# A change to a kernel

A Trainium2 kernel in raw Bass. Each change is traced through the code before it is run; then its result is given, and at the end why.

## The inputs

From the reference program:

~~~python
D_MODEL = 1024
BATCH = 1
SEQ = 512
DEPTH = 2
DEC_BATCH = 8
DEC_SEQ = 8
PAST_LEN = 4096
PAGE_SIZE = 128
D_PLE = 256
D_FF = 2816
D_HALF = D_MODEL // 2
H_A = 4
DK_A = D_HALF // H_A
DV_A = D_HALF // H_A
H_B = 4
DK_B = D_HALF // 2 // H_B
DV_B = D_HALF // H_B
GLA_RANK = 16
GLA_GATE_NORM = 16.0
H_C = 4
DK_C = D_MODEL // H_C
DV_C = 2 * D_MODEL // H_C
ROPE_THETA = 10000.0
CHUNK = 64
EPS = 1e-6
N_AB_LAYERS = (DEPTH + 1) // 2
N_RET_LAYERS = DEPTH // 2
AB_SIZES = (H_A * DK_A, H_A * DK_A, H_A * DV_A, H_A * DV_A,
            H_B * DK_B, H_B * DK_B, H_B * DV_B, GLA_RANK, H_B * DV_B)
RET_SIZES = (H_C * DK_C, H_C * DK_C, H_C * DV_C, H_C * DV_C)
kernel_name = "hgrn2_gla_retnet_macaron_step"
F32 = jnp.float32
_drawn_inputs = setup_inputs
def setup_inputs(seed: int = 0) -> dict:
    key = jax.random.key(seed)
    ks = iter(jax.random.split(key, 40))
    def nrm(shape, scale):
        return jax.random.normal(next(ks), shape, F32) * scale
    def gain(shape):
        return 1.0 + nrm(shape, 0.02)
    d_ab_in = sum(AB_SIZES)
    d_ret_in = sum(RET_SIZES)
    return {
        "x_prompt": nrm((BATCH, SEQ, D_MODEL), 1.0),
        "x_sample": nrm((DEC_BATCH, DEC_SEQ, D_MODEL), 1.0),
        "state_hgrn": nrm((N_AB_LAYERS, DEC_BATCH, H_A, DK_A, DV_A), 0.5),
        "state_gla": nrm((N_AB_LAYERS, DEC_BATCH, H_B, DK_B, DV_B), 0.5),
        "state_ret": nrm((N_RET_LAYERS, DEC_BATCH, H_C, DK_C, DV_C), 0.5),
        "p_prompt": nrm((DEPTH, BATCH, SEQ, D_PLE), 1.0),
        "p_sample": nrm((DEPTH, DEC_BATCH, DEC_SEQ, D_PLE), 1.0),
        "norm_ffn1": gain((DEPTH, D_MODEL)),
        "ffn1_w_in": nrm((DEPTH, D_MODEL, 2 * D_FF), D_MODEL ** -0.5),
        "ffn1_w_out": nrm((DEPTH, D_FF, D_MODEL), D_FF ** -0.5),
        "norm_mix": gain((DEPTH, D_MODEL)),
        "ab_w_in": nrm((N_AB_LAYERS, D_MODEL, d_ab_in), D_MODEL ** -0.5),
        "ab_w_gk2": nrm((N_AB_LAYERS, GLA_RANK, H_B * DK_B), GLA_RANK ** -0.5),
        "ab_b_gk": nrm((N_AB_LAYERS, H_B * DK_B), 0.1),
        "hgrn_lb_logits": nrm((N_AB_LAYERS + 1, H_A * DK_A), 0.5),
        "ab_gn_hgrn": gain((N_AB_LAYERS, DV_A)),
        "ab_gn_gla": gain((N_AB_LAYERS, DV_B)),
        "ab_w_out": nrm((N_AB_LAYERS, H_A * DV_A + H_B * DV_B, D_MODEL), D_MODEL ** -0.5),
        "ret_w_in": nrm((N_RET_LAYERS, D_MODEL, d_ret_in), D_MODEL ** -0.5),
        "ret_gn": gain((N_RET_LAYERS, DV_C)),
        "ret_w_out": nrm((N_RET_LAYERS, H_C * DV_C, D_MODEL), (H_C * DV_C) ** -0.5),
        "norm_ffn2": gain((DEPTH, D_MODEL)),
        "ffn2_w_in": nrm((DEPTH, D_MODEL, 2 * D_FF), D_MODEL ** -0.5),
        "ffn2_w_out": nrm((DEPTH, D_FF, D_MODEL), D_FF ** -0.5),
        "norm_ple": gain((DEPTH, D_MODEL)),
        "ple_w_gate": nrm((DEPTH, D_MODEL, D_MODEL), D_MODEL ** -0.5),
        "ple_w_proj": nrm((DEPTH, D_PLE, D_MODEL), D_PLE ** -0.5),
        "norm_final": gain((D_MODEL,)),
    }
def setup_inputs(seed=0):
    import zlib
    import numpy as np
    out = dict(_drawn_inputs(seed))
    spreads = {}
    factors = {'norm_ffn1': 3.616,
     'ab_gn_hgrn': 20.274,
     'ab_gn_gla': 20.114,
     'ret_gn': 61.032,
     'norm_ffn2': 5.853,
     'norm_ple': 64.0,
     'norm_final': 9.657}
    for name, (base, spread) in spreads.items():
        noise = np.random.default_rng([zlib.crc32(name.encode()), seed]).standard_normal(out[name].shape)
        drawn = base * np.exp(spread * noise) if base else spread * noise
        out[name] = __import__('jax').numpy.asarray(drawn.astype(out[name].dtype))
    for name, factor in factors.items():
        out[name] = (out[name] * factor).astype(out[name].dtype)
    return out
~~~

## The kernel

This version passes the check below. Parts that the changes do not touch are left out, as marked.

~~~python
import numpy as np
import concourse.bass as bass
import concourse.mybir as mybir
F32 = mybir.dt.float32
F32R = mybir.dt.float32r
I32 = mybir.dt.int32
ALU = mybir.AluOpType
ACT = mybir.ActivationFunctionType
P = 128
D = 1024
NB = D // P
TP, TS = 512, 64
T = TP + TS
TH = T // 2
NBAT, LS = 8, 8
# ... lines 16 to 40 left out
N_UNITS = NTILE - HEAD // 2 + 3 * NB // 2
def in_order(steps):
    at = {}
# ... lines 44 to 54 left out
LIFT_ORDER = in_order(((1, 3), (0, 2), (-1, 1), (0, 7), (-1, 5), (0, 4), (-1, 6)))
# ... lines 56 to 64 left out
def reached(order, w, q):
    f, k = divmod(w.v, N_UNITS)
    return f * len(order) + order[k, q]
H = 4
CH = TP // P
BATCHES = (0, 4, 1, 5, 2, 6, 3, 7)
# ... lines 71 to 79 left out
def early(eng, n):
    return n if isinstance(n, int) else eng.to_reg(n)
class Lin:
    def __init__(self, c, k=0, i=None, start=0):
        if i is None or isinstance(i, int):
            c, k = c + k * (i or 0), 0
        self.c, self.k, self.i, self.start = c, k, i, start
    def __add__(self, n):
        return Lin(self.c + n, self.k, self.i, self.start)
    def div(self, d):
        assert self.k % d == 0
        return Lin(self.c // d, self.k // d, self.i, self.start)
    def mod(self, d):
        assert self.k % d == 0
        return self.c % d
    def lowest(self):
        return self.c + self.k * self.start
    def value(self):
        return self.c if not self.k else self.i * self.k + self.c
FROM_ONE = ("taken0", "taken1", "o_done", "oss", "orms", "ot", "omixl", "kl", "turned_out",
            "hid_low", "rkv", "rmix", "rnew", "ratt", "rturned_out")
def count(name, n):
    n = n if isinstance(n, Lin) else Lin(n)
    assert n.lowest() >= 0 and (not n.k or n.lowest() > 0 or name in FROM_ONE), name
    return (n + 1 if name in FROM_ONE else n).value()
def two(ap):
    return ap.rearrange("p (a b) -> p a b", a=2)
def build(nc, d, out):
    at = [16512]
    def sb(name, cols, dt=F32, where=None):
        n = int(np.prod(cols)) * 4
        if where is None:
            where = at[0]
            at[0] = (where + n + 31) // 32 * 32
        return nc.alloc_sbuf_tensor_at(name, [P] + list(cols), dt, offset=where)
# ... lines 115 to 130 left out
    ones = sb("ones", [P])
# ... lines 132 to 142 left out
    spare = at[0] + 4 * T * 4
    hid = [sb("hid_high", [8, T], F32R), sb("hid_low", [8, T], F32R)]
    free = at[0]
    at[0] = free - 2 * 8 * T * 4
# ... lines 147 to 157 left out
    hb = sb("ff_hidden", [2, 4, TH], where=rms_at)
    highs = sb("ff_blocks_b", [21, TH], F32R, where=xh_at)
    snap_a = sb("ff_snap_a", [TH], where=xh_at + 21 * TH * 4)
    snap_z = sb("ff_snap_z", [TH], where=xh_at + 22 * TH * 4)
    snap_u = sb("ff_snap_u", [2, TH], where=xh_at + 23 * TH * 4)
    hsum = sb("ff_hidden_sums", [4, TH], where=xh_at + 25 * TH * 4)
# ... lines 164 to 167 left out
    def slot(unit, q, low):
        first = unit.n % 2
# ... lines 170 to 176 left out
    def bank(unit, q):
        b = XBANK if q == 2 else (ZBANK if q in (3, 5) else WBANK)[unit.v % 2]
        return ps[:, b, 0:TH]
    at[0] = free
# ... lines 181 to 186 left out
    at[0] = free
# ... lines 188 to 204 left out
    S0 = sb("S0", [NBAT, P])
    Sn = sb("Sn", [NBAT, P])
    vm = sb("vm", [2, NBAT, P])
# ... lines 208 to 214 left out
    at[0] = free
# ... lines 216 to 218 left out
    so = sb("so", [2, 4 * P], where=free + 2 * T * 4)
    kdm = sb("kdm", [4, 2 * P], where=sq_at)
# ... lines 221 to 227 left out
    qd = sb("qd", [2, TS + 32])
# ... lines 229 to 237 stand in the diff
    Ds = ctab[0:TS, TP:TP + TS]
# ... lines 239 to 247 left out
    def S(name):
        if name not in sems:
            sems[name] = nc.alloc_semaphore(name)
        return sems[name]
# ... lines 252 to 275 left out
    def landed(n):
        r, c = n.mod(NRAW), n.c
        halves = sum(1 for k in paired if k < c and k % NRAW == r)
        return f"landed{r}", count(f"landed{r}", Lin(16 * (c // NRAW + 1 - halves), 16 * n.k // NRAW, n.i))
# ... lines 280 to 287 left out
    def product_done(eng, w, q):
        eng.wait_ge(S("product"), reached(PE_ORDER, w, q))
    def lo_ready(eng, w, q):
        if q in (3, 4):
            eng.wait_ge(S("lo_made"), w.n + (2 if q == 3 else 1))
        else:
            eng.wait_ge(S("w_low"), reached(SPLIT_ORDER, w, q))
# ... lines 295 to 330 left out
    def ready_k(eng, ns, u, i):
        u = u + -2
        if ns == 1:
            eng.wait_ge(S("k_ready"), count("k_ready", Lin(1, 1, i, 1)))
        else:
            eng.wait_ge(S(f"taken{u.mod(2)}"), count(f"taken{u.mod(2)}", u.div(2) + 1))
    def ready_q(eng, ns, u, i):
        u = u + -2
        if ns == 1:
            eng.wait_ge(S("q_ready"), count("q_ready", Lin(1, 1, i, 1)))
# ... lines 341 to 348 left out
    def _(sp):
# ... lines 350 to 366 left out
        def unit_pieces(w, before):
# ... lines 368 to 374 left out
            sp.wait_ge(S("sum"), reached(SUM_ORDER, before, 3))
            half_piece(w, 0, 0)
            lo_ready(sp, before, 2)
            sp.wait_ge(S("sum"), reached(SUM_ORDER, before, 4))
# ... lines 379 to 402 left out
    def _(pe):
# ... lines 404 to 414 left out
        def unit(n, u, rhs, K, w0=0, before=None, between=None, ks=None):
# ... lines 416 to 419 left out
            if before is None and between is None:
                product(s, w0, rhs, K, slot).then_inc(S("unit"), 1)
                return
            for k in ks or range(K):
# ... lines 424 to 432 left out
                if k == K - 1:
                    last.then_inc(S("unit"), 1)
# ... lines 435 to 446 left out
        def gated_group(ns, n, u, i, pair, previous_norm, following=True):
# ... lines 448 to 489 left out
            def free_turn():
                reached = early(pe, count("turned_out", G("turned_out", turn[0])))
                pe.wait_ge(S("ones"), 1)
                pe.wait_ge(S("turned_out"), reached)
# ... lines 494 to 526 left out
            def outputs(s):
# ... lines 528 to 541 left out
                if s:
                    last.then_inc(S("own_tokens"), 1)
                    pe.wait_ge(S("own_tokens"), count("own_tokens", pair + 1))
# ... lines 545 to 571 left out
            def put_in(k):
                def run(q):
                    for step in between.get((k, q), ()):
                        step()
                return run
            for k in range(2 * ns + (2 if following else 0)):
                unit(n + k, u + k, xin, NB, between=put_in(k))
            if not following:
                for k in range(2 * ns, 2 * ns + 2):
                    unit(n + k, u + k, hin, NB, ks=range(NB - 2), between=put_in(k), before=mixed)
                    put_in(k)(3)
                head_norm(ns, i, pair, 1)
                for block in (NB - 2, NB - 1):
                    for k in range(2 * ns, 2 * ns + 2):
                        unit(n + k, u + k, hin, NB, ks=[block], before=mixed)
        def mixed(k):
            pe.wait_ge(S("omixl"), count("omixl", k + 1))
        def head_norm(ns, i, pair, s):
            pe.wait_ge(S("osq"), count("osq", group_count("osq", ns, i, pair, s + 1)))
            for a in range(2):
                last = nc.tensor.matmul(ps[:, 4 + a, 0:TH], lhsT=ones[:, :],
                                        rhs=hsq[max(s, 0)][:, a * TH:(a + 1) * TH], start=True, stop=True)
            last.then_inc(S("oss"), 1)
        def retention_head(n, u, i, before_last=False, last_head=False):
            R = lambda k, per: Lin(k, per, i)
            def turn_k(kk):
                pe.wait_ge(S("rturned_out"), count("rturned_out", R(kk, 6)))
                if kk == 0:
                    pe.wait_ge(S("rot_k0"), count("rot_k0", R(1, 1)))
                    pe.wait_ge(S("rot_k1"), count("rot_k1", R(1, 1)))
                for c in range(CH):
                    nc.tensor.transpose(ps[:, 7, c * P:(c + 1) * P], rk[:, kk, c * P:(c + 1) * P], ident[:, :])
                nc.tensor.transpose(ps[0:TS, 6, 0:P], rk[:, kk, TP:T], ident[:, :]).then_inc(S("rturned"), 1)
# ... lines 605 to 610 left out
            def scores(j):
# ... lines 612 to 615 left out
                for kk in range(2):
                    if j < 4:
                        last = nc.tensor.matmul(ps[:, 4 + j % 2, 0:TP - P * j], lhsT=rk[:, kk, P * j:P * j + P],
                                                rhs=rq[:, kk, P * j:TP], start=(kk == 0), stop=(kk == 1))
                    else:
                        last = nc.tensor.matmul(ps[0:TS, 6, 0:TS], lhsT=rk[:, kk, TP:T], rhs=rq[:, kk, TP:T],
                                                start=(kk == 0), stop=(kk == 1))
                last.then_inc(S("rscores"), 1)
# ... lines 624 to 634 left out
            def prompt_state(kk):
                pe.wait_ge(S("ro_out"), count("ro_out", R(3 + kk, 5)))
                for j in range(CH):
                    last = nc.tensor.matmul(ps[:, 4 + kk, :], lhsT=kd[:, j, kk * P:(kk + 1) * P], rhs=rvt[:, j, :],
                                            start=(j == 0), stop=(j == CH - 1))
                last.then_inc(S("rstate"), 1)
            def old_states(r):
                if r == 0:
                    pe.wait_ge(S("qd"), count("qd", R(1, 1)))
                    pe.wait_ge(S("qd_pad"), 1)
# ... lines 645 to 657 stand in the diff
                pe.wait_ge(S("rnew"), count("rnew", R(8, 16)))
                for vb in range(4):
                    nc.tensor.matmul(ps[:, 6, vb * TS:(vb + 1) * TS], lhsT=rvt[0:TS, CH, vb * P:(vb + 1) * P],
                                     rhs=ratts[0:TS, :], start=(vb == 0), stop=True, skip_group_check=True)
            def place_old(r):
                pe.wait_ge(S("sel_in"), 16)
                pe.wait_ge(S("rold_out"), count("rold_out", R(r + 1, 2)))
                for vb in range(4):
                    last = nc.tensor.matmul(ps[:, 6, vb * TS:(vb + 1) * TS], lhsT=so[:, r, vb * P:(vb + 1) * P],
                                            rhs=place[:, r, :], start=False, stop=(r == 1), skip_group_check=True)
                if r:
                    last.then_inc(S("ro_done"), 1)
            def new_states(q, kk):
                j = 2 * q + kk
                if j == 0:
                    pe.wait_ge(S("kdm"), count("kdm", R(1, 1)))
                    pe.wait_ge(S("ratt"), count("ratt", R(5, 5)))
                    pe.wait_ge(S("rold_out"), count("rold_out", R(1, 2)))
                elif j == 4:
                    pe.wait_ge(S("ro_out"), count("ro_out", R(5, 5)))
                    pe.wait_ge(S("rold_out"), count("rold_out", R(2, 2)))
                else:
                    pe.wait_ge(S("rnew"), count("rnew", R(2 * j, 16)))
                for a in range(2):
                    rows = slice(32 * a, 32 * a + 32)
                    last = nc.tensor.matmul(ps[:, 6 + a, :], lhsT=kdm[rows, q, kk * P:(kk + 1) * P],
                                            rhs=rvt[rows, CH, :], start=True, stop=True)
                last.then_inc(S("rkv"), 1)
            def mean():
                pe.wait_ge(S("ro_out"), count("ro_out", R(5, 5)))
                pe.wait_ge(S("rstate_out"), count("rstate_out", R(2, 2)))
                for vb in range(4):
                    for a in range(2):
                        last = nc.tensor.matmul(ps[:, 4 + a, 0:TH], lhsT=ones[:, :],
# ... lines 692 to 694 left out
            def variance(vb):
                if vb == 0:
                    pe.wait_ge(S("rcent"), count("rcent", R(4, 4)))
                pe.wait_ge(S("rsq"), count("rsq", R(vb + 1, 4)))
                for a in range(2):
                    last = nc.tensor.matmul(ps[:, 4 + a, 0:TH], lhsT=ones[:, :], rhs=sq[:, vb % 2, a * TH:(a + 1) * TH],
                                            start=(vb == 0), stop=(vb == 3))
                last.then_inc(S("rvar" if vb == 3 else "rsq_read"), 1)
            between = {
# ... lines 704 to 706 left out
                (3, 0): [lambda: scores(3)], (3, 2): [lambda: turn_v(2)],
                (4, 0): [lambda: outputs(0)], (4, 1): [lambda: turn_v(3)], (4, 2): [lambda: outputs(1)],
# ... lines 709 to 720 stand in the diff
                    for step in between.get((k, q), ()):
                        step()
                return run
            for k in range(8 if last_head else 12):
# ... lines 725 to 733 stand in the diff
                projection(n + 12, u + 12, ready=lambda k: R(k + 1, 4))
        def projection(n, u, ready=None, between={}):
            for m in range(NB):
# ... lines 737 to 739 left out
                unit(n + m // 2, u + m, hin, 4, w0=4 * (m % 2), before=wait if m == 0 and ready else None)
                for step in between.get(m, ()):
                    step()
        def pair_product(w, q, free, reached, ready=None):
            past(pe, free, reached)
# ... lines 745 to 771 left out
        def first_unit(norm, n, u, quarter=2):
# ... lines 773 to 775 left out
            unit(n, u, xin, NB, before=lambda k: pe.wait_ge(S("xl_made"), count("xl_made", NB * norm + k + 1)),
                 between=between)
        pe.wait_ge(S("ones"), count("ones", 1))
        for ph_ in phases:
            n, u, norm = Lin(ph_["n"]), Lin(ph_["u"]), ph_["norm"]
            if ph_["kind"] == "ffn":
                j0, units = ph_["j"], ph_["units"]
                first_unit(norm, n, u, quarter=3 if norm in (0, 4) else 2)
                for k in range(1, HEAD):
                    unit(n + k, u + k, xin, NB)
# ... lines 786 to 805 left out
                for m in range(NB):
                    unit(n + m // 2, u + m, lambda r, k: plain[r][:, k, :], TAIL, w0=TAIL * (m % 2),
# ... lines 808 to 851 left out
    def _(act):
        def split(n, used):
# ... lines 854 to 857 left out
            act.wait_ge(S("unit"), count("unit", used))
# ... lines 859 to 875 left out
        def gated_group(ns, n, u, i, pair, previous, following):
# ... lines 877 to 886 left out
            def step(k):
                split(n + (k + 2), u + (k + 1))
# ... lines 889 to 963 left out
        def ffn(norm, n, u, j0, units):
# ... lines 965 to 974 left out
            def source(w, q):
# ... lines 976 to 984 left out
                act.wait_ge(S("sum"), reached(SUM_ORDER, w, {7: 3, 5: 1, 6: 2, 3: 4}[q]))
                return half(w.n + 1, 0) if q == 7 else wsum[:, {5: 0, 6: 1, 3: 2}[q], :]
            def lift(w, q):
                c = slice(0, w.pairs * P)
                src = source(w, q)
                at = LIFT_ORDER[w.v % N_UNITS, q]
# ... lines 991 to 998 left out
            def high(w, q):
# ... lines 1000 to 1003 left out
                if w is units[0] and q == 2:
                    act.wait_ge(S("unit"), count("unit", u + (HEAD - 1)))
# ... lines 1006 to 1010 left out
            def silu(w, a):
                if a:
                    act.wait_ge(S("out2"), w.v + 1)
                else:
                    act.wait_ge(S("out3"), w.v + 1)
                nc.scalar.activation(fa[:, a, :], fa[:, a, :], ACT.Silu).then_inc(S(f"silu{a}"), 1)
# ... lines 1017 to 1060 left out
            for c in range(N_UNITS + 1):
                new, old, older, ahead = stage(units, c)
# ... lines 1063 to 1109 left out
                if ahead:
                    lift(ahead, 6)
                if closes(old):
                    silu(old, 0)
# ... lines 1114 to 1130 left out
        def retention_head(n, u, i, before_last=False, last_head=False):
            R = lambda k, per: Lin(k, per, i)
            o = 8 if last_head else 12
            def step(k):
                split(n + (k + 2), u + (k + 1 if k < o else o + 2 * (k - o + 1)))
# ... lines 1136 to 1141 left out
            def silu(gb):
                act.wait_ge(S(f"taken{(u + 4 + gb).mod(2)}"),
                            count(f"taken{(u + 4 + gb).mod(2)}", (u + 4 + gb).div(2) + 1))
                nc.scalar.activation(rg[:, gb, :], rv[:, gb % 2, :], ACT.Silu).then_inc(S("rgate"), 1)
# ... lines 1146 to 1149 left out
            for kk in range(2):
                if kk:
                    step(0)
                act.wait_ge(S("rturned"), count("rturned", R(1 + kk, 6)))
                for c in range(CH):
                    nc.scalar.activation(kd[:, c, kk * P:(kk + 1) * P], ps[:, 7, c * P:(c + 1) * P], ACT.Copy,
                                         scale=kdec[:, c:c + 1])
                nc.scalar.activation(kd[0:TS, CH, kk * P:(kk + 1) * P], ps[0:TS, 6, 0:P], ACT.Copy, scale=kdecs)\
                    .then_inc(S("rturned_out"), 1)
            step(1)
            turned_v(0)
            for k in range(2, 4):
                turned_v(k - 1)
                step(k)
            def old_out(r):
                act.wait_ge(S("rold"), count("rold", R(r + 1, 2)))
                nc.scalar.activation(so[:, r, :], ps[:, 7, :], ACT.Copy).then_inc(S("rold_out"), 1)
# ... lines 1167 to 1169 left out
            old_out(0)
            step(4)
            silu(0)
            output(2)
            output(3)
            step(5)
            silu(1)
# ... lines 1177 to 1190 stand in the diff
                if vb >= 2:
                    act.wait_ge(S("rsq_read"), count("rsq_read", R(vb - 1, 3)))
                nc.scalar.activation(sq[:, vb % 2, :], ro[:, vb, :], ACT.Square).then_inc(S("rsq"), 1)
            step(9)
            act.wait_ge(S("rvar"), count("rvar", R(1, 1)))
            nc.scalar.activation(two(rr), ps[:, 4:6, 0:TH], ACT.Sqrt, bias=eps, scale=1.0 / 512).then_inc(S("rrms"), 1)
# ... lines 1197 to 1202 stand in the diff
            if not last_head:
                step(10)
                step(11)
                for k in range(12, 12 if before_last else 16):
                    step(k)
# ... lines 1208 to 1211 left out
        split(Lin(0), 0)
        split(Lin(1), 0)
        for m in range(NB):
            norm_prep(0, m, lambda: act.wait_ge(S(f"x_in{m}"), count(f"x_in{m}", 16)))
        for ph_ in phases:
            n, u, norm = Lin(ph_["n"]), Lin(ph_["u"]), ph_["norm"]
# ... lines 1218 to 1227 left out
            elif ph_["kind"] == "ab":
# ... lines 1229 to 1237 left out
                with act.Fori(1, H - 1) as i:
                    gated_group(1, Lin(n.c, 4, i, 1), Lin(u.c, 4, i, 1), i, None,
# ... lines 1240 to 1253 left out
            elif ph_["kind"] == "ret":
                for k in range(4):
                    split(n + (k + 2), u + (k + 1))
                with act.Fori(0, H - 2) as i:
                    retention_head(Lin(n.c + 4, N_RET, i), Lin(u.c + 4, 12 + NB, i), i)
                retention_head(n + (4 + (H - 2) * N_RET), u + (4 + (H - 2) * (12 + NB)), H - 2, before_last=True)
                n, u = n + (H - 1) * N_RET, u + (4 + (H - 1) * (12 + NB) - NB)
                retention_head(n, u, H - 1, last_head=True)
# ... lines 1262 to 1282 left out
    def _(dve):
# ... lines 1284 to 1292 left out
        def scaled(dst, u):
            dve.wait_ge(S("unit"), count("unit", u + 1))
            nc.vector.tensor_tensor(two(dst), pair_of(u), two(rinv[:, :]), ALU.mult).then_inc(S(f"taken{u.mod(2)}"), 1)
        def add_to_x(m, u, scale):
            dve.wait_ge(S("unit"), count("unit", u + 1))
# ... lines 1298 to 1309 left out
        def gated_group(ns, n, u, i, pair, previous, following):
            G = lambda name, k: group_count(name, ns, i, pair, k)
            U = gU[:, :] if ns == 1 else decay[:, pair, :]
            def picked(lev):
                for s in range(ns):
                    j = lev * ns + s
                    reached = early(dve, count("scores", G("scores", j + 1)))
                    dve.wait_ge(S("masks_in"), 16)
                    dve.wait_ge(S("scores"), reached)
# ... lines 1319 to 1359 left out
            def gated(s):
                dve.wait_ge(S("sig"), count("sig", G("sig", 4 if ns == 1 else s + 1)))
                nc.vector.tensor_tensor(gate[:, s, :], gate[:, s, :], s1[:, :], ALU.mult).then_inc(S("gate"), 1)
# ... lines 1363 to 1444 left out
            if following:
# ... lines 1446 to 1449 left out
                else:
                    dve.wait_ge(S("unit"), count("unit", u + (2 * ns + 2)))
# ... lines 1452 to 1454 left out
        def ffn(norm, n, u, j0, units):
            f = j0 // TAIL
            def head_scaled(dst, k):
                past(dve, "head_gated", HEAD // 2 * f + k // 2)
                dve.wait_ge(S("unit"), count("unit", u + (k + 1)))
# ... lines 1460 to 1480 left out
            def low(w, q):
                c = slice(0, w.pairs * P)
                if q in (1, 2):
                    dve.wait_ge(S("act_high"), reached(ACT_HIGH_ORDER, w, q))
                else:
                    dve.wait_ge(S("pool_high"), reached(POOL_HIGH_ORDER, w, q))
                if w is units[0] and q in (1, 5, 6):
                    src = {1: half(w.n, 0), 5: wsum[:, 0, :], 6: wsum[:, 1, :]}[q]
                else:
# ... lines 1490 to 1492 left out
                    else:
                        dve.wait_ge(S("lifted"), reached(SPLIT_ORDER, w, q) - 3 * (f + 1))
# ... lines 1495 to 1557 left out
            def hidden_sum(j, t):
# ... lines 1559 to 1568 left out
                if t == 1:
                    if j == 0:
                        dve.wait_ge(S("unit"), count("unit", u + HEAD))
# ... lines 1572 to 1621 left out
            for c in range(N_UNITS + 1):
                new, old, older, ahead = stage(units, c)
# ... lines 1624 to 1668 left out
                if closes(old):
                    if ahead:
                        low(ahead, 5)
                        low(ahead, 6)
# ... lines 1673 to 1687 left out
                if ahead:
                    low(ahead, 5)
# ... lines 1690 to 1699 left out
                if ahead:
                    low(ahead, 6)
# ... lines 1702 to 1707 left out
        def keys_ready(i, ahead):
            h = i + ahead
            dve.wait_ge(S("sig"), count("sig", group_count("sig", 1, i, None, 4 * ahead + 2)))
            nc.vector.tensor_scalar(gU[:, :], s1[:, :], one_lb_at(h), lb_at(h), ALU.mult, ALU.add)
            nc.vector.tensor_scalar(gk[:, :], s2[:, :], one_lb_at(h), None, ALU.mult).then_inc(S("k_ready"), 1)
        def queries_ready(i, ahead):
            dve.wait_ge(S("sig"), count("sig", group_count("sig", 1, i, None, 4 * ahead + 3)))
# ... lines 1715 to 1731 left out
        def one_lb_at(i):
            return bounds[:, 1, i, :]
# ... lines 1734 to 1740 stand in the diff
                nc.vector.tensor_tensor(rtd[:, :], rz[:, 1, :], sinT[:, :], ALU.mult).then_inc(S("rot_a"), 1)
                dve.wait_ge(S("rot_a"), count("rot_a", R(first, 2)))
                nc.vector.tensor_tensor(dst[:, 0, :], dst[:, 0, :], rtd[:, :], ALU.subtract).then_inc(S(second), 1)
            tail[0]()
            scaled(rz[:, 0, :], u)
            split(n + 2)
            tail[1]()
            scaled(rz[:, 1, :], u + 1)
            split(n + 3)
# ... lines 1750 to 1755 stand in the diff
            split(n + 5)
            scaled(rz[:, 1, :], u + 3)
            rotate(rk, "rot_k0", 2, 3)
        def retention_head(n, u, i, before_last=False, last_head=False):
            R = lambda k, per: Lin(k, per, i)
            def picked(j):
                dve.wait_ge(S("rscores"), count("rscores", R(j + 1, 5)))
# ... lines 1763 to 1768 left out
                    nc.vector.tensor_tensor(ratts[0:TS, :], ps[0:TS, 6, 0:TS], Ds, ALU.mult).then_inc(S("ratt"), 1)
# ... lines 1770 to 1776 stand in the diff
                picked(k)
                if k >= 2:
                    dve.wait_ge(S("rturned"), count("rturned", R(k + 1, 6)))
# ... lines 1780 to 1786 stand in the diff
                if gb >= 2:
                    dve.wait_ge(S("rgate"), count("rgate", R(gb - 1, 4)))
                else:
                    dve.wait_ge(S("rturned"), count("rturned", R(5 + gb, 6)))
                scaled(rv[:, gb % 2, :], u + (4 + gb))
                split(n + (6 + gb))
            def centred():
                dve.wait_ge(S("rmean"), count("rmean", R(1, 1)))
                for vb in range(4):
                    nc.vector.scalar_tensor_tensor(out=two(ro[:, vb, :]), in0=ps[:, 4:6, 0:TH], scalar=-1.0 / 512,
                                                   in1=two(ro[:, vb, :]), op0=ALU.mult, op1=ALU.add)\
                        .then_inc(S("rcent"), 1)
            def gated():
                dve.wait_ge(S("rgate"), count("rgate", R(4, 4)))
                for vb in range(4):
                    dve.wait_ge(S("rsq"), count("rsq", R(vb + 1, 4)))
                    nc.vector.scalar_tensor_tensor(out=ro[:, vb, :], in0=ro[:, vb, :], scalar=gnormR[:, vb:vb + 1],
                                                   in1=rg[:, vb, :], op0=ALU.mult, op1=ALU.mult)\
                        .then_inc(S("rnorm"), 1)
            def normed():
# ... lines 1807 to 1811 left out
                    nc.vector.tensor_tensor(ro[:, vb, :], ro[:, vb, :], rr, ALU.mult).then_inc(S("rmix"), 1)
# ... lines 1813 to 1826 stand in the diff
                gated()
# ... lines 1828 to 1830 left out
                normed()
                projected(6)
                projected(7)
# ... lines 1834 to 1841 stand in the diff
                if m % 2 == 1:
# ... lines 1843 to 1859 left out
        split(Lin(0))
        split(Lin(1))
# ... lines 1862 to 1871 left out
        for ph_ in phases:
            n, u, norm = Lin(ph_["n"]), Lin(ph_["u"]), ph_["norm"]
# ... lines 1874 to 1884 left out
            elif ph_["kind"] == "ab":
# ... lines 1886 to 1888 left out
                dve.wait_ge(S("unit"), count("unit", u + 1))
# ... lines 1890 to 1903 left out
                with dve.Fori(1, H - 1) as i:
                    gated_group(1, Lin(n.c, 4, i, 1), Lin(u.c, 4, i, 1), i, None,
# ... lines 1906 to 1938 left out
            else:
# ... lines 1940 to 1951 left out
                for m in range(NB):
                    dve.wait_ge(S("unit"), count("unit", u + (m + 1)))
# ... lines 1954 to 1970 left out
    def _(pool):
# ... lines 1972 to 1982 left out
        def gated_group(ns, u, i, pair, previous):
            G = lambda name, k: group_count(name, ns, i, pair, k)
            U = gU[:, :] if ns == 1 else decay[:, pair, :]
            reached = early(pool, count("turned_out", G("turned_out", 0)))
            pool.wait_ge(S("ones"), 1)
            pool.wait_ge(S("turned_out"), reached)
# ... lines 1989 to 1993 left out
            reached = early(pool, count("kl", G("kl", 0)))
            pool.wait_ge(S("ones"), 1)
            pool.wait_ge(S("kl"), reached)
# ... lines 1997 to 2029 left out
            reached = early(pool, count("turned_out", G("turned_out", 2 * ns + 3)))
            pool.wait_ge(S("ones"), 1)
            pool.wait_ge(S("turned_out"), reached)
            dst = out["hgrn_p"][i] if ns == 1 else out["gla_p"][pair]
            pool.dma_start(dst, St[:, CH - 1, :]).then_inc(S("S_out"), 16)
            reached = early(pool, count("turned_out", G("turned_out", 2 * ns + 4)))
            pool.wait_ge(S("ones"), 1)
            pool.wait_ge(S("turned_out"), reached)
# ... lines 2038 to 2050 left out
        def ffn(f, u, units):
# ... lines 2052 to 2062 left out
            def high(w, q):
# ... lines 2064 to 2067 left out
                else:
                    pool.wait_ge(S("sum"), reached(SUM_ORDER, w, {7: 3, 5: 1, 6: 2, 3: 4}[q]))
# ... lines 2070 to 2072 left out
                if w is units[0] and q in (7, 3, 4):
                    pool.wait_ge(S("unit"), u + (HEAD - 1 if q == 7 else HEAD))
                nc.gpsimd.tensor_copy(slot(w, q, 0)[:, c], src[:, c]).then_inc(S("pool_high"), 1)
            def weight_sum(w, s):
# ... lines 2077 to 2083 left out
                elif s == 2:
# ... lines 2085 to 2087 left out
                    pool.wait_ge(S("sum"), reached(SUM_ORDER, w, 1))
# ... lines 2089 to 2091 left out
                else:
                    half_landed(pool, w, "12")
                    pool.wait_ge(S("lo_made"), w.n)
                    pool.wait_ge(S("sum"), reached(SUM_ORDER, w, 2))
# ... lines 2096 to 2105 left out
            for c in range(N_UNITS + 1):
                new, old, older, ahead = stage(units, c)
# ... lines 2108 to 2112 left out
                if ahead:
                    weight_sum(ahead, 1)
                    high(ahead, 5)
                if new and not closes(old):
                    high(new, 4)
                if ahead:
                    weight_sum(ahead, 2)
                    high(ahead, 6)
                if new and closes(old):
                    high(new, 4)
                if ahead:
                    weight_sum(ahead, 3)
        def load_tables(h):
            pool.dma_start(ctab[:, :], d["ctab"][h]).then_inc(S("ctab_in"), 16)
        def rotate(u, R, dst, k, a, done):
# ... lines 2128 to 2130 left out
            nc.gpsimd.tensor_tensor(rtp[:, :], rz[:, 0, :], sinT[:, :], ALU.mult).then_inc(S("rot_b"), 1)
            pool.wait_ge(S("rot_b"), count("rot_b", R(a, 2)))
# ... lines 2133 to 2138 stand in the diff
            nc.gpsimd.tensor_tensor(qd[:, :, 0:TS], rq[:, :, TP:T], qdec.unsqueeze(1).broadcast_to([P, 2, TS]), ALU.mult)\
                .then_inc(S("qd"), 1)
            pool.wait_ge(S("rturned_out"), count("rturned_out", R(2, 6)))
            pool.wait_ge(S("rot_k0"), count("rot_k0", R(1, 1)))
            pool.wait_ge(S("rot_k1"), count("rot_k1", R(1, 1)))
            pool.wait_ge(S("sel_in"), 16)
# ... lines 2145 to 2157 stand in the diff
                pool.wait_ge(S("rstate_out"), reached)
                pool.dma_start(out["ret_p"][i], rSt[:, :, :]).then_inc(S("rSt_stored"), 16)
            for q in range(4):
                reached = early(pool, count("rnew", R(4 * q + 4, 16)))
# ... lines 2162 to 2174 stand in the diff
                rotate(u + 8, lambda k, per: R(k + per, per), rq, 1, 1, "rot_q1")
            for vb in range(4):
# ... lines 2177 to 2179 left out
            if not last_head:
                rotate(u + 8, lambda k, per: R(k + per, per), rk, 3, 2, "rot_k1")
            pool.wait_ge(S("rSt_stored"), count("rSt_stored", R(16, 16)))
        nc.gpsimd.memset(ones[:, :], 1.0).then_inc(S("ones"), 1)
        for ph_ in phases:
# ... lines 2185 to 2187 left out
            elif ph_["kind"] == "ab":
# ... lines 2189 to 2194 left out
                gated_group(1, Lin(u0 + 3), 0, None, None)
                with pool.Fori(1, H) as i:
                    gated_group(1, Lin(u0 + 3, 4, i, 1), i, None, (1, i, None, -1))
                gated_group(2, Lin(u0 + 3 + 4 * H), None, 0, (1, H - 1, None, 0))
                gated_group(2, Lin(u0 + 3 + 4 * H + N_GLA), None, 1, (2, None, 0, 1))
                heads_low(2, None, 1, 1)
            elif ph_["kind"] == "ret":
# ... lines 2202 to 2204 left out
                for b in range(4):
                    pool.dma_start(rS0[:, b, :, :], d["s_ret"][BATCHES[b]]).then_inc(S(f"rS0_in{b}"), 16)
                pool.dma_start(sel[:, :], d["sel"]).then_inc(S("sel_in"), 16)
                nc.gpsimd.memset(qd[:, :, TS:TS + 32], 0.0).then_inc(S("qd_pad"), 1)
                pool.wait_ge(S("rope_in"), count("rope_in", 32))
                load_tables(0)
                u0 = Lin(ph_["u"])
                rotate(u0, lambda k, per: Lin(k), rq, 1, 1, "rot_q1")
                rotate(u0, lambda k, per: Lin(k), rk, 3, 2, "rot_k1")
                with pool.Fori(0, H - 2) as i:
                    retention_head(Lin(ph_["u"] + 4, 12 + NB, i), i)
# ... lines 2216 to 2223 stand in the diff
            norm_total(norm + 1)
    block_cm.__exit__(None, None, None)
# ... lines 2226 to 2324 left out
def kernel(**inputs):
# ... lines 2326 to 2341 left out
    s_ret = a["state_ret"][0].transpose(1, 0, 2, 3).reshape(H * NBAT, 2, P, 4 * P).transpose(0, 2, 1, 3)
# ... lines 2343 to 2368 left out
~~~

## The check

Each version is built for the chip and then run in the instruction-level simulator with its race detector on. The run must end, and the outputs must be finite and agree with the reference within bounds. A version can fail by a data race, a semaphore race, a deadlock, NaN or inf, wrong values, a read of memory that it has not written, or a refusal by the build. The simulator fills memory that was never written with NaN and refuses most reads of bytes that still belong to an earlier tile.

## Change 1, to the kernel above

~~~diff
--- before.py
+++ after.py
@@ -229,9 +229,15 @@
     rS0 = sb("rS0", [4, 2, 4 * P])
     rSt = sb("rSt", [2, 4 * P])
     ctab = sb("ctab", [CT])
+    second_at = [spare - 4 * T * 4, spare - 4 * T * 4 + 16 * P * 2, spare + 4 * T * 4, spare + 4 * T * 4 + 16 * P * 2]
+    rS1 = [sb(f"rS1_{b}", [2, 4 * P], where=second_at[b]) for b in range(4)]
     cosT = sb("cosT", [T])
     sinT = sb("sinT", [T])
+    last_at = [free, free + (2 + 2) * T * 4, free + (2 + 2) * T * 4 + 32 * P, at[0] - 2 * T * 4]
+    rS1_last = [sb(f"rS1_last_{b}", [2, 4 * P], where=last_at[b]) for b in range(4)]
     sel = sb("sel", [2 * TS + 4])
+    def state(b, last_head):
+        return rS0[:, b, :, :] if b < 4 else (rS1_last if last_head else rS1)[b - 4][:, :, :]
     ro = sb("ro", [4, T], where=spare)
     rg = sb("rg", [4, T], where=spare + 8 * T * 4)
     Dm = ctab[:, 0:TP]
@@ -645,13 +651,16 @@
                     pe.wait_ge(S("rturned_out"), count("rturned_out", R(6, 6)))
                 else:
                     pe.wait_ge(S("rnew"), count("rnew", R(8, 16)))
+                if r:
+                    pe.wait_ge(S("rS1_in"), count("rS1_in", Lin(64, 64, i)))
                 for j in range(4):
-                    pe.wait_ge(S(f"rS0_in{j}"), count(f"rS0_in{j}", Lin(16 * (r + 1), 32, i)))
+                    if not r:
+                        pe.wait_ge(S(f"rS0_in{j}"), count(f"rS0_in{j}", Lin(16, 16, i)))
                 for kk in range(2):
                     for j in range(4):
                         b = BATCHES[4 * r + j]
                         last = nc.tensor.matmul(ps[32 * j:32 * j + 32, 7, :], lhsT=qd[:, kk, LS * b:LS * b + 32],
-                                                rhs=rS0[:, j, kk, :], start=(kk == 0), stop=(kk == 1))
+                                                rhs=state(4 * r + j, last_head)[:, kk, :], start=(kk == 0), stop=(kk == 1))
                 last.then_inc(S("rold"), 1)
             def own_tokens():
                 pe.wait_ge(S("ratt"), count("ratt", R(5, 5)))
@@ -709,12 +718,12 @@
                 (4, 3): [lambda: scores(4), lambda: old_states(0)],
                 (5, 0): [lambda: new_states(0, 0)], (5, 1): [lambda: outputs(2), lambda: new_states(0, 1)],
                 (5, 2): [lambda: new_states(1, 0)], (5, 3): [lambda: outputs(3), lambda: new_states(1, 1)],
-                (6, 0): [lambda: prompt_state(0)], (6, 2): [lambda: prompt_state(1)],
-                (7, 2): [lambda: old_states(1)], (7, 3): [own_tokens, lambda: place_old(0)],
-                (8, 0): [lambda: place_old(1)], (8, 1): [lambda: new_states(2, 0)],
-                (8, 2): [lambda: new_states(2, 1)], (8, 3): [lambda: new_states(3, 0)],
-                (9, 0): [lambda: new_states(3, 1), mean], (9, 3): [lambda: variance(0)],
-                (10, 0): [lambda: variance(1)], (10, 1): [lambda: variance(2), lambda: variance(3)],
+                (6, 0): [lambda: prompt_state(0)], (6, 1): [lambda: old_states(1)],
+                (6, 2): [lambda: prompt_state(1)], (6, 3): [own_tokens, lambda: place_old(0)],
+                (7, 0): [lambda: place_old(1)], (7, 1): [lambda: new_states(2, 0)],
+                (7, 2): [lambda: new_states(2, 1)], (7, 3): [lambda: new_states(3, 0)],
+                (8, 0): [lambda: new_states(3, 1)], (8, 1): [mean], (9, 0): [lambda: variance(0)],
+                (9, 1): [lambda: variance(1)], (9, 2): [lambda: variance(2)], (9, 3): [lambda: variance(3)],
             }
             def put_in(k):
                 def run(q):
@@ -725,9 +734,7 @@
                 unit(n + k, u + k, xin, NB, between=put_in(k))
             if last_head:
                 projection(n + 8, u + 8, between={
-                    0: [lambda: place_old(1), lambda: new_states(2, 0)],
-                    1: [lambda: new_states(2, 1), lambda: new_states(3, 0)],
-                    2: [lambda: new_states(3, 1), mean], 4: [lambda: variance(0), lambda: variance(1)],
+                    0: [lambda: new_states(3, 1)], 1: [mean], 4: [lambda: variance(0), lambda: variance(1)],
                     5: [lambda: variance(2), lambda: variance(3)]})
                 projection(n + 12, u + (8 + NB), ready=lambda k: Lin(4 * (H - 1) + k + 1))
             elif not before_last:
@@ -1177,14 +1184,15 @@
             for kk in range(2):
                 act.wait_ge(S("rstate"), count("rstate", R(kk + 1, 2)))
                 nc.scalar.activation(rSt[:, kk, :], ps[:, 4 + kk, :], ACT.Copy).then_inc(S("rstate_out"), 1)
+                if kk == 0:
+                    old_out(1)
             step(6)
             silu(2)
-            old_out(1)
-            step(7)
-            silu(3)
             act.wait_ge(S("ro_done"), count("ro_done", R(5, 5)))
             nc.scalar.activation(ro[:, :, TP:T], ps[:, 6, 0:4 * TS].rearrange("p (v t) -> p v t", v=4), ACT.Copy)\
                 .then_inc(S("ro_out"), 1)
+            step(7)
+            silu(3)
             step(8)
             for vb in range(4):
                 act.wait_ge(S("rcent"), count("rcent", R(vb + 1, 4)))
@@ -1197,6 +1205,8 @@
             if last_head:
                 step(10)
                 step(11)
+            if not last_head:
+                act.wait_ge(S("rS1_out"), count("rS1_out", R(64, 64)))
             for vb in range(4):
                 act.wait_ge(S("rmix"), count("rmix", R(vb + 1, 4)))
                 nc.scalar.activation(hid[0][:, vb, :], ro[:, vb, :], ACT.Copy).then_inc(S("rmixh"), 1)
@@ -1734,7 +1744,7 @@
         def lb_at(i):
             return bounds[:, 0, i, :]
         def queries_keys(n, u, R, norm_steps=None):
-            tail = norm_steps or [lambda: None] * 3
+            tail = norm_steps or [lambda: None] * 4
             def rotate(dst, second, first, k):
                 dve.wait_ge(S(f"taken{(u + k).mod(2)}"), count(f"taken{(u + k).mod(2)}", (u + k).div(2) + 1))
                 nc.vector.tensor_tensor(dst[:, 0, :], rz[:, 0, :], cosT[:, :], ALU.mult)
@@ -1750,6 +1760,7 @@
             tail[2]()
             rotate(rq, "rot_q0", 1, 1)
             split(n + 4)
+            tail[3]()
             dve.wait_ge(S("rot_q0"), count("rot_q0", R(1, 1)))
             dve.wait_ge(S("rot_q1"), count("rot_q1", R(1, 1)))
             scaled(rz[:, 0, :], u + 2)
@@ -1770,7 +1781,7 @@
             def new_states(q, kk):
                 dve.wait_ge(S("rkv"), count("rkv", R(2 * q + kk + 1, 8)))
                 for a in range(2):
-                    st = rS0[:, (2 * q + a) % 4, kk, :]
+                    st = state(2 * q + a, last_head)[:, kk, :]
                     nc.vector.scalar_tensor_tensor(out=st, in0=st, scalar=gam, in1=ps[:, 6 + a, :],
                                                    op0=ALU.mult, op1=ALU.add).then_inc(S("rnew"), 1)
             for k in range(4):
@@ -1780,7 +1791,7 @@
                 scaled(rv[:, k % 2, :], u + k)
                 split(n + (k + 2))
             for gb in range(4):
-                for q, kk in ((), ((0, 0), (0, 1), (1, 0)), ((1, 1),), ())[gb]:
+                for q, kk in ((), ((0, 0), (0, 1), (1, 0)), ((1, 1),), ((2, 0), (2, 1)))[gb]:
                     new_states(q, kk)
                 if gb == 0:
                     picked(4)
@@ -1813,14 +1824,12 @@
             if last_head:
                 def projected(m):
                     add_to_x(m, u + (8 + m), 1.0)
+                new_states(3, 0)
                 projected(0)
-                new_states(2, 0)
+                new_states(3, 1)
                 projected(1)
                 split(n + 10)
-                new_states(2, 1)
-                new_states(3, 0)
                 projected(2)
-                new_states(3, 1)
                 centred()
                 projected(3)
                 split(n + 11)
@@ -1834,8 +1843,7 @@
                 split(n + 13)
                 return
             queries_keys(n + 8, u + 8, lambda k, per: R(k + per, per),
-                         [lambda: (new_states(2, 0), new_states(2, 1)),
-                          lambda: (new_states(3, 0), new_states(3, 1), centred(), gated()), normed])
+                         [lambda: (new_states(3, 0), new_states(3, 1), centred()), gated, lambda: None, normed])
             if before_last:
                 return
             for m in range(NB):
@@ -2133,6 +2141,17 @@
             nc.gpsimd.tensor_tensor(dst[:, 1, :], dst[:, 1, :], rtp[:, :], ALU.add).then_inc(S(done), 1)
         def retention_head(u, i, before_last=False, last_head=False):
             R = lambda k, per: Lin(k, per, i)
+            def second_states():
+                reached = early(pool, count("unit", u))
+                pool.wait_ge(S("ones"), 1)
+                pool.wait_ge(S("unit"), reached)
+                for b in range(4, NBAT):
+                    if last_head and b == 5:
+                        pool.wait_ge(S("rscores"), count("rscores", R(5, 5)))
+                        pool.wait_ge(S("qd"), count("qd", R(1, 1)))
+                    pool.dma_start(state(b, last_head), d["s_ret"][Lin(BATCHES[b], NBAT, i).value()]).then_inc(S("rS1_in"), 16)
+            if not last_head:
+                second_states()
             pool.wait_ge(S("ctab_in"), count("ctab_in", R(16, 16)))
             pool.wait_ge(S("rot_q0"), count("rot_q0", R(1, 1)))
             pool.wait_ge(S("rot_q1"), count("rot_q1", R(1, 1)))
@@ -2145,13 +2164,14 @@
             nc.gpsimd.tensor_tensor(kdm[0:TS, :, :], kd[0:TS, CH, :].unsqueeze(1).broadcast_to([TS, 4, 2 * P]),
                                     row_of[0:TS, :].unsqueeze(2).broadcast_to([TS, 4, 2 * P]), ALU.mult)\
                 .then_inc(S("kdm"), 1)
-            def reload(b):
-                reached = early(pool, count(f"rS_out{b % 4}", Lin(16 * (b // 4 + 1), 32, i)))
+            if last_head:
+                second_states()
+            def next_states(b):
+                reached = early(pool, count(f"rS_out{b}", R(16, 16)))
                 pool.wait_ge(S("ones"), 1)
-                pool.wait_ge(S(f"rS_out{b % 4}"), reached)
-                ahead = Lin(BATCHES[(b + 4) % NBAT] + (b + 4) // NBAT * NBAT, NBAT, i)
-                pool.dma_start(rS0[:, b % 4, :, :], d["s_ret"][ahead.value()])\
-                    .then_inc(S(f"rS0_in{b % 4}"), 16)
+                pool.wait_ge(S(f"rS_out{b}"), reached)
+                pool.dma_start(rS0[:, b, :, :], d["s_ret"][Lin(BATCHES[b] + NBAT, NBAT, i).value()])\
+                    .then_inc(S(f"rS0_in{b}"), 16)
             def store_prompt():
                 reached = early(pool, count("rstate_out", R(2, 2)))
                 pool.wait_ge(S("ones"), 1)
@@ -2162,13 +2182,13 @@
                 pool.wait_ge(S("ones"), 1)
                 pool.wait_ge(S("rnew"), reached)
                 for b in (2 * q, 2 * q + 1):
-                    pool.dma_start(out["ret_s"][Lin(BATCHES[b], NBAT, i).value()], rS0[:, b % 4, :, :])\
-                        .then_inc(S(f"rS_out{b % 4}"), 16)
+                    pool.dma_start(out["ret_s"][Lin(BATCHES[b], NBAT, i).value()], state(b, last_head))\
+                        .then_inc(S(f"rS_out{b}" if b < 4 else "rS1_out"), 16)
                 if q == 1:
                     store_prompt()
-                if q == 1 or (q == 3 and not last_head):
-                    for b in range(2 * q - 2, 2 * q + 2):
-                        reload(b)
+            if not last_head:
+                for b in range(4):
+                    next_states(b)
             if not last_head:
                 load_tables(i + 1)
             if not last_head:
@@ -2216,8 +2236,10 @@
                 retention_head(u0 + (4 + (H - 2) * (12 + NB)), H - 2, before_last=True)
                 retention_head(u0 + (4 + (H - 1) * (12 + NB) - NB), H - 1, last_head=True)
                 for b in range(4):
-                    pool.wait_ge(S(f"rS0_in{b}"), count(f"rS0_in{b}", 16 * 2 * H))
-                    pool.wait_ge(S(f"rS_out{b}"), count(f"rS_out{b}", 32 * H))
+                    pool.wait_ge(S(f"rS0_in{b}"), count(f"rS0_in{b}", 16 * H))
+                    pool.wait_ge(S(f"rS_out{b}"), count(f"rS_out{b}", 16 * H))
+                pool.wait_ge(S("rS1_in"), count("rS1_in", 64 * H))
+                pool.wait_ge(S("rS1_out"), count("rS1_out", 64 * H))
             else:
                 pool.wait_ge(S("hid_low"), count("hid_low", ph_["j"]))
                 pool.dma_start(praw[:, :, :], d["pT"][ph_["layer"]]).then_inc(S("praw_in"), 16)
~~~

### Trace

1. Hunks in order.
- H1 adds `rS1` (hid space), `rS1_last` (aliases at `free` and over `cosT`/`sinT`) and `state()`.
- H2: `old_states(1)` waits `rS1_in` at 64(i+1); `rS0_in{j}` now counts 16 per head.
- H3 moves the PE steps up: `old_states(1)` to (6,1), tokens to (6,3), `new_states(2,0)` to (7,1), `mean` to (8,1), variances to (9,0..3). H4 trims the last head's projection steps.
- H5: ACT does `old_out(1)` between the two `rstate` copies, and the token copy before `step(7)`.
- H6: ACT waits `rS1_out` before writing `hid[0]`.
- H7 and H8: `queries_keys` gets four tails, the fourth after `split(n + 4)`.
- H9 to H12: DVE updates `state(...)`, does (2,0) and (2,1) at gb 3, and the tails become [new_states(3,*) and centred, gated, nothing, normed].
- H13 to H16: Pool `second_states`, `next_states`, stores on `rS_out{b}` or `rS1_out`, final waits.

2. Do the four `rS1` buffers fit? T = 576, so four rows of T are 9216 bytes, and a state is 2*512*4 = 4096. `spare - 4 * T * 4` is the start of `hid_high`, and two states there take 8192, short of `ro` at `spare`. `spare + 4 * T * 4` is the start of `hid_low`; 8192 again ends before `rg` at `spare + 8 * T * 4`. The fit holds, but it shares rows 0..3 of both hid buffers.

3. When are those rows free? `second_states` waits `unit` at u. In a Fori head the projection is u+12..u+19 and the next u is u+20, so the wait means that the projection has read hid. On the way out, ACT waits `rS1_out` at R(64, 64) before `hid[0][:, vb, :]`. Four stores of 16 give exactly 64 per head, so only full completion meets it. The same holds for `rS1_in`: its next head's loads come after that head's projection, later on PE than the wait in `old_states(1)`.

4. Last head: hid still holds head H-2's result, hence `rS1_last`. Block 3 covers 4096 of the 4608 bytes of `cosT` and `sinT`; Pool has waited `rot_q0`, `rot_q1`, `rot_k0` and `rot_k1` by then, and the last head rotates nothing. Blocks at `free + 4 * T * 4` wait for `rscores` 5 and `qd`. The first one starts at `free`, whose owner is in left-out lines; nothing printed contradicts the placement.

5. PSUM bank 7 at (6,1), head 0: PE waits `rnew` 8. DVE makes 6 of these at gb 1 and 2 at gb 2, each after an `rkv`. So all reads of bank 7 by DVE are done, and `rold_out` 1 was needed by j == 0. `place_old(1)` at (7,0) waits `rold_out` 2, which ACT gives after `rstate` 1 from (6,0) and `rold` 2 from (6,1). No cycle arises there.

6. (7,1) waits `ro_out` 5. ACT reaches the token copy after `step(6)`, which needs unit u+7, and `silu(2)`, which needs DVE's `scaled` for u+6. Both follow from unit n+6 ending. `ro_done` comes from (7,0). Then `rnew` 10 and 12 come at DVE gb 3, and `rnew` 14 for (8,0) from tail 0 after DVE's split(n+9), for which ACT's `step(7)` needs only unit u+8. These run through.

7. `kdm` lies at `sq_at`; is it still read when ACT squares? Square waits `rcent`, which follows `rmean` from PE's `mean` at (8,1), after the last `new_states` at (8,0). MATMULs complete in program order, by the Trainium skill's TensorE page, so this is ordered.

8. Variance at (9,0)..(9,3): the third square waits `rsq_read` 1 and the fourth `rsq_read` 2, given at (9,0) and (9,1). ACT reaches the squares after `step(8)`, unit u+9. PE runs unit n+9 with weights from `step(7)`. `rvar` arrives, ACT does `step(9)` and writes `rr`.

9. Now the moved `normed`. DVE in a non-last head runs `queries_keys(n + 8, u + 8, ...)` as: tail 0, scaled, split(n+10), gated, scaled, split(n+11), nothing, `rotate(rq...)`, split(n+12), and only then `tail[3]()`, that is `normed`, the sole source of `rmix`. What gives split(n+12) on DVE its input?

10. ACT's `step(k)` is `split(n + (k + 2), ...)`, so set n+12 is `step(10)`. ACT's printed order after `rrms` is:
- `if last_head: step(10); step(11)`, skipped here;
- `act.wait_ge(S("rS1_out"), ...)`;
- `act.wait_ge(S("rmix"), count("rmix", R(vb + 1, 4)))` and the `hid[0]` copy, four times;
- `if not last_head: step(10)`.
So ACT makes set n+12 only after all four `rmix` of this head.

11. Does DVE's split need ACT's split of the same set? Its body is in left-out lines. ACT's takes `used` and waits `unit` for the slot to be free, while DVE's takes only n, and `lo_ready` names `w_low` as a second stage. In the FFN, `low` waits `act_high` or `pool_high` first. A low part is the remainder after the high part, so it cannot be made before the high part exists. The printed calls fit that: DVE split(n+10) pairs with ACT `step(8)`, split(n+11) with `step(9)`, split(n+12) with `step(10)`.

12. Before the change `normed` was tail 2, ahead of split(n+12), when DVE had needed only `step(9)`, already past. After it, head 0 gives: DVE in split(n+12) waits for ACT's high of n+12; ACT waits for `rmix` 1 of head 0; `rmix` is issued by `normed`, behind that split. `FROM_ONE` shifts both sides of the `rmix` count alike and gives no slack. Each engine issues in order, so neither gets past.

13. Can something else release it? PE finishes unit n+11 with old weights at most, then needs n+12. Pool stores states, loads the next ones and `ctab`, rotates, and makes the low parts in `hid[1]`. None of them increments `rmix`. The last head escapes, as its `step(10)` stands before the `rmix` wait, but head 0 is met first.

14. Remaining places: `next_states(b)` waits `rS_out{b}` at R(16,16), and initial plus three reloads give 16*H, equal to the final wait. `rS1_in` totals 64*H. New operands are SBUF tensors of the same shape as before. `rr` is held across `rotate(rq...)`; whether its bytes alias `rtd` is in left-out lines.

15. Weighing: the new buffers and counts close where lines are printed. The cycle between DVE's split(n+12) and ACT's `rmix` wait does not depend on timing and should stop the first retention head. The one unseen link is the body of DVE's split, and its calls fit no other reading well. The forecast is a deadlock.

Verdict before the run: it deadlocks (chance of passing: 6 in 100).

### Result

The version deadlocked.

~~~text
DeadlockException: Deadlock detected!
simulate(): machine quiescent with 11 timeline(s) still parked — deadlock:
  Core 0: DVE waits for ACT, ACT waits for DVE.
  The program has branches, so an instruction said to be still to come may never run.
  Core 0: DVE is stuck at I-33623 (TensorTensor, kernel.py:1298): hi_made (Sem198) is 279 and must be >= 280. ACT I-25984 (Activation, kernel.py:866) adds 1 on each pass of its loop, and ACT is stuck in that loop at I-26148; 123 more instructions would add to it.
  Core 0: ACT is stuck at I-26148 (Activation, kernel.py:1212): rmix (Sem111) is 1 and must be >= 2. DVE I-33628 (TensorTensor, kernel.py:1823) would add 1, but comes 3 instructions after I-33623, where DVE is stuck; 11 more instructions would add to it.
  Core 0: SP is stuck at I-1260 (DMACopy, kernel.py:368): lo_made (Sem129) is 279 and must be >= 280. DVE I-33434 (TensorTensor, kernel.py:1298) adds 1 on each pass of its loop, and DVE is stuck in that 
~~~

## Trying a fix

Steps 9 to 12 found it: DVE at line 1298 needs `hi_made` 280 and has 279, while ACT at 1212 needs `rmix` 2 and has 1. Restoring `normed` to tail 2 supplies `rmix` before split(n+12), also keeping `rr` from spanning `rotate`.

~~~diff
--- before.py
+++ after.py
@@ -1844,5 +1844,5 @@
                 return
             queries_keys(n + 8, u + 8, lambda k, per: R(k + per, per),
-                         [lambda: (new_states(3, 0), new_states(3, 1), centred()), gated, lambda: None, normed])
+                         [lambda: (new_states(3, 0), new_states(3, 1), centred()), gated, normed, lambda: None])
             if before_last:
                 return
~~~

`normed` now needs `rrms`, which ACT gives after `step(9)` and the variances of unit n+9; neither needs DVE's later split(n+12). `rmix` then frees ACT for `step(10)`. No count or buffer changes. The remaining risk is a race or second wait cycle around the new `rS1` buffers, hidden so far by the stop, but the printed orders there close, so a pass is likely. Chance of passing: 85 in 100.

The patched version passed the check.

In the simulator the check found no wait cycle, no race and no value out of bounds; the patched version was not run on a chip. What else `normed` needs rests on left-out lines of its body; the pass shows only that whatever it waits for arrives. The patch cures the fault and adds no wait. It gives up one part of the change: `normed` again precedes `rotate(rq, "rot_q0", 1, 1)`, and `tail[3]()` does nothing. ACT's `step(10)`, put before its `rmix` waits, is another place to mend, not run. No run tested the other hunks alone.

## Why change 1 failed

Each engine issues its stream in order, so a signal may not stand behind a stage that waits for the partner's half, where the partner issues that half only after waiting for that signal. This comes from the code and the message. Before the change, the place of `normed` at tail 2 protected these lines. The Trainium skill's PSUM page calls the VectorE and ScalarE queues strict FIFO, so a chip would hang too (not run).

The trace in hindsight. The forecast was right. Step 12 decided it, on the orders listed in steps 9 and 10. Step 11 rested on left-out lines, since the body of DVE's split is not printed; the message's `hi_made` wait, fed by an ACT Activation, bears it out. Step 4 left the owner of the bytes at `free` to left-out lines; the patched version keeps that placement and passes, which says nothing of a chip. Step 14 left open whether `rr` shares bytes with `rtd`. The trace named no second fault.

To carry over. When a signalling step is moved past a pipeline stage on one engine, find where the partner engine issues its half of that same numbered stage, and check that this half does not stand behind a wait on the moved signal, separately for the loop's heads and the last one.
